# A change to a kernel

A Trainium2 kernel in raw Bass. Each change is traced through the code before it is run; then its result is given, and at the end why.

## The inputs

From the reference program:

~~~python
D_MODEL = 1024
BATCH = 1
SEQ = 512
DEPTH = 1
CHUNK = 64
D_MIX = D_MODEL
HEAD_DIM = 64
D_CONV = D_MIX // 2
D_SPATIAL = D_MIX - D_CONV
N_CONV_GROUPS = D_CONV // HEAD_DIM
N_SP_HEADS = D_SPATIAL // HEAD_DIM
N_MIX_HEADS = N_CONV_GROUPS + N_SP_HEADS
CONV_WIDTH = 3
SP_BLOCK = 128
D_IN = 3 * D_CONV + 2 * D_SPATIAL
N_EXPERTS = 16
N_EXPERT_GROUPS = 4
EXPERTS_PER_GROUP = N_EXPERTS // N_EXPERT_GROUPS
TOP_K = 2
D_EXPERT = D_MODEL // 2
N_ADA = 6
EPS = 1e-6
kernel_name = "hybrid_conv_gmlp_grouped_moe_adaln"
_drawn_inputs = setup_inputs
def setup_inputs(seed: int = 0) -> dict:
    key = jax.random.key(seed)
    ks = jax.random.split(key, 20)
    f32 = jnp.float32
    nrm = lambda k, shape, s: jax.random.normal(k, shape, f32) * s
    return {
        "x": nrm(ks[0], (BATCH, SEQ, D_MODEL), 1.0),
        "c": nrm(ks[1], (BATCH, D_MODEL), 1.0),
        "w_ada": nrm(ks[2], (DEPTH, D_MODEL, N_ADA * D_MODEL), 0.2 * D_MODEL ** -0.5),
        "b_ada": nrm(ks[3], (DEPTH, N_ADA * D_MODEL), 0.02),
        "norm1_g": 1.0 + nrm(ks[4], (DEPTH, D_MODEL), 0.02),
        "norm2_g": 1.0 + nrm(ks[5], (DEPTH, D_MODEL), 0.02),
        "w_in": nrm(ks[6], (DEPTH, D_MODEL, D_IN), D_MODEL ** -0.5),
        "conv_w": nrm(ks[7], (DEPTH, CONV_WIDTH, D_CONV), CONV_WIDTH ** -0.5),
        "conv_b": nrm(ks[8], (DEPTH, D_CONV), 0.02),
        "sp_norm_g": 1.0 + nrm(ks[9], (DEPTH, D_SPATIAL), 0.02),
        "sp_w": nrm(ks[10], (DEPTH, N_SP_HEADS, SP_BLOCK, SP_BLOCK), SP_BLOCK ** -0.5),
        "sp_b": 1.0 + nrm(ks[11], (DEPTH, N_SP_HEADS, SP_BLOCK), 0.02),
        "mix_out_g": 1.0 + nrm(ks[12], (DEPTH, D_MIX), 0.02),
        "w_out": nrm(ks[13], (DEPTH, D_MIX, D_MODEL), D_MIX ** -0.5),
        "router_w": nrm(ks[14], (D_MODEL, N_EXPERTS), D_MODEL ** -0.5),
        "router_b": nrm(ks[15], (N_EXPERTS,), 0.01),
        "exp_w_gate": nrm(ks[16], (DEPTH, N_EXPERTS, D_MODEL, D_EXPERT), D_MODEL ** -0.5),
        "exp_w_up": nrm(ks[17], (DEPTH, N_EXPERTS, D_MODEL, D_EXPERT), D_MODEL ** -0.5),
        "exp_w_down": nrm(ks[18], (DEPTH, N_EXPERTS, D_EXPERT, D_MODEL), D_EXPERT ** -0.5),
        "final_g": 1.0 + nrm(ks[19], (D_MODEL,), 0.02),
    }
def setup_inputs(seed=0):
    import zlib
    import numpy as np
    out = dict(_drawn_inputs(seed))
    spreads = {}
    factors = {'norm1_g': 8.0,
     'norm2_g': 7.048,
     'conv_b': 64.0,
     'sp_norm_g': 8.0,
     'sp_b': 8.0,
     'mix_out_g': 8.0,
     'router_b': 4.941,
     'final_g': 7.967}
    for name, (base, spread) in spreads.items():
        noise = np.random.default_rng([zlib.crc32(name.encode()), seed]).standard_normal(out[name].shape)
        drawn = base * np.exp(spread * noise) if base else spread * noise
        out[name] = __import__('jax').numpy.asarray(drawn.astype(out[name].dtype))
    for name, factor in factors.items():
        out[name] = (out[name] * factor).astype(out[name].dtype)
    return out
~~~

## The kernel

This version passes the check below. Parts that the changes do not touch are left out, as marked.

~~~python
from contextlib import ExitStack
import concourse.bass as bass
from concourse import mybir
ALU = mybir.AluOpType
ACT = mybir.ActivationFunctionType
F32 = mybir.dt.float32
F32R = mybir.dt.float32r
F16 = mybir.dt.float16
I32 = mybir.dt.int32
AX = mybir.AxisListType
P = 128
BANK = 512
EPS = 1e-6
BIG = 1e30
def trunk_kernel(nc, x, c, w_ada, b_ada, norm1_g, norm2_g, w_in, conv_w, conv_b, sp_norm_g, sp_w,
                 sp_b, mix_out_g, w_out, router_w, router_b, exp_w_gate, exp_w_up, exp_w_down,
                 final_g, out):
    _, SEQ, D = x.shape
    E = router_w.shape[1]
    F = exp_w_gate.shape[3]
    T = SEQ // P
    CAP_TILES = SEQ // P
    K = D // P
# ... lines 24 to 29 left out
    G = 4
# ... lines 31 to 40 left out
    FIRST_MOE_PIECE = 28
# ... lines 42 to 51 left out
    KB = 1024
    RING_AT = BASE
    SPLIT_AT = RING_AT + RING * UNIT * 4
    X_AT = SPLIT_AT + SLOTS * 2 * PIECE * 4
    HT_AT = X_AT + T * D * 4
    A_AT = HT_AT + 32 * KB
    B_AT, C_AT = A_AT + 8 * KB, A_AT + 16 * KB
    S_AT = A_AT + 24 * KB
    CONST_AT = S_AT + 6 * KB
    def at(name, offset, shape, dt):
        return nc.alloc_sbuf_tensor_at(name, shape, dt, offset=offset)
# ... lines 63 to 65 left out
    xs = at("xs", X_AT, [P, T, D], F32)
# ... lines 67 to 78 left out
    conv_std = at("conv_std", B_AT + 4 * KB, [P, SEQ], F32)
    conv_r = at("conv_r", B_AT + 6 * KB, [P, SEQ], F32)
    ones_row = at("ones_row", B_AT, [P, P], F32)
    g2_b = at("g2_b", C_AT, [P, D], F32)
    g1_b = at("g1_b", C_AT + 4 * KB, [P, D], F32)
    scale2_b = at("scale2_b", A_AT, [P, D], F32)
    shift2_b = at("shift2_b", A_AT + 4 * KB, [P, D], F32)
    h2_tok = at("h2_tok", B_AT, [P, 2, D], F32)
    wsT = at("wsT", S_AT, [P, H, P], F32)
    spg_b = at("spg_b", S_AT + 4 * KB, [P, DS], F32)
    ada1 = at("ada1", S_AT, [P, BANK], F32)
    ada2 = at("ada2", S_AT + 2 * KB, [P, BANK], F32)
    n2_row = at("n2_row", S_AT + 4 * KB, [P, BANK], F32)
    diag2 = at("diag2", S_AT, [P, T, P], F32)
    comb = at("comb", S_AT + 2 * KB, [P, T * E], F32)
    h2T = at("h2T", HT_AT, [P, K, SEQ], F32)
    xT_hi = at("xT_hi", HT_AT + 16 * KB, [P, K, P], F32R)
# ... lines 96 to 107 stand in the diff
        t = at(name, late[0], [parts, cols], dt)
        late[0] += -(-cols * (2 if dt == F16 else 4) // 32) * 32
        return t
    rankm = keep_late("rankm", T * E, F32)
    w_tok = keep_late("w_tok", 2 * T, F32)
    row_of = keep_late("row_of", 2 * T, I32)
    tok_of = keep_late("tok_of", E, I32)
    tok_now = keep_late("tok_now", 2, I32)
    slot_iota = keep_late("slot_iota", P, F32)
    tok_id = keep_late("tok_id", T, F16)
    over = keep_late("over", 64, I32)
    low_tri = keep_late("low_tri", P, F16)
    ones16 = keep_late("ones16", P, F16)
    rb_b = keep_late("rb_b", E, F32)
    mask16 = keep_late("mask16", T * E, F16)
    assert late[0] <= C_AT + 6 * KB
    head_ones4 = at("head_ones4", A_AT + 2 * KB, [P, P], F32)
# ... lines 125 to 142 left out
    ident = keep("ident", P)
# ... lines 144 to 153 left out
    with ExitStack() as ctx:
        bank = ctx.enter_context(nc.psum_tensor("bank", [P, 8, BANK], F32))
        def sem(name):
            return ctx.enter_context(nc.semaphore(name))
        h2_dram = nc.dram_tensor("h2_dram", [SEQ, D], F32).ap()
        y_dram = nc.dram_tensor("y_dram", [E * P, D], F32).ap()
        landed = [sem(f"unit_landed{s}") for s in range(RING)]
        x_in = [sem(f"x_in{t}") for t in range(T)]
        vec_in, ws_in, spg_in, n2_in, rw_in, rb_in, fin_in = map(sem, (
            "vectors_in", "w_s_in", "sp_gain_in", "norm2_row_in", "router_w_in", "router_b_in", "final_gain_in"))
        ada_b_in = [sem(f"ada_bias_in{q}") for q in range(3)]
        hi_ready, lo_pool, lo_dve, piece_used, ada_used = map(sem, (
            "hi_ready", "lo_by_pool", "lo_by_dve", "piece_used", "ada_unit_used"))
        step, pool_step = sem("dve_step"), sem("pool_step")
        consts, s_eps, s_ho, s_hones, s_expT, s_expand, s_ones, s_late = map(sem, (
            "identity_ready", "eps_ready", "head_ones_set", "head_ones_ready", "expand_turned", "expand_ready",
            "ones_row_ready", "late_constants"))
        s_vT, s_vcols, s_silu_c, s_ws_masked, s_wsT, s_wsT_sb = map(sem, (
# ... lines 172 to 178 stand in the diff
            "gelu_done", "v_squares", "v_rms", "v_normed", "c_ready", "v_mixed", "sp_gated"))
        s_z, s_spsq, s_spred, s_spstd, s_spn = map(sem, ("ch_ready", "sp_squares", "sp_sums", "sp_rms", "sp_normed"))
        s_y, s_ysq, s_nsum, s_nstd, s_rc, s_exp = map(sem, (
            "conv_y_ready", "conv_squares", "conv_sums", "conv_rms", "conv_r_ready", "conv_r_spread"))
        s_spT, s_sphi, s_yT = map(sem, ("sp_turned", "sp_hi_ready", "y_split"))
        s_adaq, s_bc, s_bcev, s_cols2, s_mod2 = map(sem, (
            "ada_rows_ready", "row_spread", "row_kept", "columns2_turned", "mod2_ready"))
        s_x1, s_sq2, s_std2, s_diag2, s_x2T, s_h2T, s_lgT, s_lgTs, s_lg, s_exp2 = map(sem, (
            "x1_ready", "x1_squares", "x1_rms", "diag2_ready", "x1_turned", "h2T_ready", "logits_done", "logits_kept",
            "logits_turned", "router_exp"))
        s_h2a, s_h2b = sem("h2_scaled"), sem("h2_shifted")
        s_h2st = [sem("h2_stored0"), sem("h2_stored1")]
        s_mask, s_rank, s_oh, s_idx, s_tok, s_route = map(sem, (
            "mask_ready", "rank_done", "onehot_ready", "tokens_found", "tok_of_ready", "routing_done"))
        gathered = [sem("tokens_gathered0"), sem("tokens_gathered1")]
        s_xrTh, s_xThi, s_xTlo, s_silu, s_act, s_fT, s_fThi, s_fTlo, s_yev = map(sem, (
            "tokens_turned", "xT_hi_ready", "xT_lo_ready", "silu_done", "act_ready", "act_turned", "fT_hi_ready",
            "fT_lo_ready", "outputs_kept"))
        ov_in, ov_h2_in, ov_pe, ov_dve, ov_silu, ov_over = map(sem, (
            "overflow_weights_in", "overflow_tokens_in", "overflow_pe", "overflow_dve", "overflow_silu", "overflow_over"))
        y_stored = [sem("outputs_stored0"), sem("outputs_stored1")]
        s_back = [sem(f"outputs_back{t}") for t in range(T)]
        s_t1, s_t2, s_sq3, s_t3, s_r3, s_t4, out_st = map(sem, (
            "x1_y1_added", "x2_ready", "x2_squares", "x2_rms", "x2_r_ready", "out_ready", "out_stored"))
        def rt(n):
# ... lines 204 to 210 stand in the diff
            if b < 3:
                eng.wait_ge(s_chunk, 3 * n + b + 1)
            else:
                eng.wait_ge(piece_used, 4 * n + 4)
# ... lines 215 to 219 left out
        def ada_third(u):
            return next((q for q in range(3) if ada_units[q] <= u < ada_units[q] + K), None)
        def chunk_unit(p):
            return chunk_units[p // 4] + (p % 4) // 2
        def moe_piece(h, n):
            return FIRST_MOE_PIECE + 8 + STEP_PIECES * h + n
# ... lines 226 to 232 left out
        def overflow(eng, tile, skip, before=None, expert=None):
            eng.wait_ge(s_route, 1)
# ... lines 235 to 252 left out
        def _(sp):
            def freed(u):
# ... lines 255 to 260 left out
                else:
                    n = 2 * (u - FIRST_MOE_UNIT) + 2
                    sp.wait_ge(lo_pool, FIRST_MOE_PIECE + pool_count(n))
# ... lines 264 to 308 left out
            def load_step(i, h, store=True):
                for n in range(STEP_UNITS):
                    sp.wait_ge(piece_used, i * (2 * STEP_PIECES) + (moe_piece(h, 2 * n + 1) + 1))
# ... lines 312 to 339 left out
            sp.dma_start(fin_b[:], final_g.rearrange("(a d) -> a d", a=1).broadcast_to([P, D])).then_inc(fin_in, 16)
# ... lines 341 to 345 left out
        def _(pool):
            nc.gpsimd.memset(ident[:], 0.0).then_inc(pool_step, 1)
            pool.wait_ge(pool_step, 1)
            nc.gpsimd.affine_select(out=ident[:], in_=ident[:], compare_op=ALU.not_equal, fill=1.0,
                                    base=0, pattern=[[-1, P]], channel_multiplier=1).then_inc(consts, 1)
            nc.gpsimd.memset(ada0[:], 0.0).then_inc(s_zeroed, 1)
# ... lines 352 to 355 left out
            def gather(e, parity, count, before=None):
                nc.gpsimd.tensor_copy(tok_now[:, parity:parity + 1], tok_of[:, bass.ds(e, 1)]).then_inc(pool_step, 1)
# ... lines 358 to 363 left out
            for p in range(FIRST_MOE_PIECE):
                if p == 14:
                    pool.wait_ge(s_mixed, 4)
                    nc.gpsimd.memset(ada1[:], 0.0).then_inc(s_zeroed, 1)
                    nc.gpsimd.memset(ada2[:], 0.0).then_inc(s_zeroed, 1)
                low(p, p + 1)
            pool.wait_ge(s_x1, 2 * T)
            nc.gpsimd.iota(slot_iota[:], pattern=[[1, P]], base=0, channel_multiplier=0,
                           allow_small_or_imprecise_dtypes=True).then_inc(s_late, 1)
            nc.gpsimd.iota(tok_id[:], pattern=[[P, T]], base=0, channel_multiplier=1,
                           allow_small_or_imprecise_dtypes=True).then_inc(s_late, 1)
            nc.gpsimd.memset(ones16[:], 1.0).then_inc(s_late, 1)
            pool.wait_ge(s_late, 3)
            nc.gpsimd.affine_select(out=low_tri[:], in_=ones16[:], compare_op=ALU.is_gt, fill=0.0,
                                    base=0, pattern=[[1, P]], channel_multiplier=-1).then_inc(s_late, 1)
            for t in range(T):
                pool.wait_ge(s_h2a, t + 1)
                nc.gpsimd.tensor_tensor(h2_tok[:, t % 2, :], h2_tok[:, t % 2, :], shift2_b[:], ALU.add).then_inc(s_h2b, 1)
                pool.wait_ge(s_h2b, t + 1)
                pool.dma_start(h2_dram[t * P:(t + 1) * P, :], h2_tok[:, t % 2, :]).then_inc(s_h2st[t % 2], 16)
# ... lines 384 to 394 stand in the diff
                def low_of(n):
                    low(moe_piece(h, n), i * 24 + (moe_piece(h, n) + 1))
                if fetch:
# ... lines 398 to 413 left out
            pool.wait_ge(s_route, 1)
# ... lines 415 to 422 left out
        def _(act_e):
# ... lines 424 to 428 left out
            for t in range(T):
                act_e.dma_start(xs[:, t, :], x[0, t * P:(t + 1) * P, :]).then_inc(x_in[t], 16)
            act_e.dma_start(spg_b[:], sp_norm_g.broadcast_to([P, DS])).then_inc(spg_in, 16)
            act_e.wait_ge(s_vcols, 1)
            nc.scalar.activation(vcols[:, 0:K], vcols[:, 0:K], ACT.Silu).then_inc(s_silu_c, 1)
            act_e.wait_ge(s_eps, 1)
            for t in range(T):
                act_e.wait_ge(x_in[t], 16)
                nc.scalar.activation(square1[:], xs[:, t, :], ACT.Square, accum_out=ss1[:, t:t + 1]).then_inc(s_sq1, 1)
                act_e.wait_ge(s_sq1, t + 1)
            nc.scalar.activation(ss1, ss1, ACT.Sqrt, bias=epsc, scale=1.0 / D).then_inc(s_std1, 1)
            def high(p, u, i=0):
                if p % 2 == 0:
                    act_e.wait_ge(landed[u % RING], i * 16 + 16 * (u // RING + 1))
                if not (isinstance(i, int) and p < SLOTS):
                    act_e.wait_ge(piece_used, i * 24 + (p - SLOTS + 1))
# ... lines 445 to 448 left out
            act_e.wait_ge(s_zeroed, 1)
# ... lines 450 to 477 left out
            act_e.wait_ge(s_zeroed, 3)
# ... lines 479 to 483 left out
            for t in range(T):
                nc.scalar.activation(bank[:, 4 + t, :], u_tok[:, t, :], ACT.Square).then_inc(s_spsq, 1)
# ... lines 486 to 489 left out
            for t in range(CT):
                act_e.wait_ge(s_y, t + 1)
                nc.scalar.activation(y_sq[:, t, :], y_conv[:, t, :], ACT.Square).then_inc(s_ysq, 1)
# ... lines 493 to 500 left out
            for n, dst in enumerate((g1_b, scale2_b, g2_b, shift2_b)):
# ... lines 502 to 504 left out
                                         ACT.Copy).then_inc(s_bcev, 1)
                if n == 1:
                    high1(24)
# ... lines 508 to 525 stand in the diff
                high1(p)
            act_e.wait_ge(s_lg, 1)
            nc.scalar.activation(rt(0), bank[:, 1, 0:T * E], ACT.Exp, scale=-1.0).then_inc(s_exp2, 1)
            high1(31)
# ... lines 530 to 536 left out
            def silu(parity, count):
                act_e.wait_ge(piece_used, count)
# ... lines 539 to 569 left out
            for t in range(T):
                act_e.wait_ge(s_t2, t + 1)
                nc.scalar.activation(out_sb[:, t, :], xs[:, t, :], ACT.Square, accum_out=ss1[:, t:t + 1]).then_inc(s_sq3, 1)
# ... lines 573 to 575 left out
        def _(dve):
            v = nc.vector
            chain = [0]
            def link(ins):
                chain[0] += 1
                ins.then_inc(step, 1)
                dve.wait_ge(step, chain[0])
# ... lines 583 to 592 left out
            v.tensor_scalar(vcols[:, ADA_COL + K:NV], vcols[:, ADA_COL + K:NV], 1.0, None, ALU.add).then_inc(s_vcols, 1)
# ... lines 594 to 602 left out
            dve.wait_ge(consts, 1)
            for t in range(T):
                v.tensor_scalar(diag1[:, t, :], ident[:], r1[:, t:t + 1], None, ALU.mult).then_inc(s_diag1, 1)
            dve.wait_ge(ada_used, 8)
            dve.wait_ge(s_zeroed, 1)
# ... lines 608 to 612 left out
            v.tensor_tensor(mod1[:].rearrange("p (r j) -> p r j", r=4), turned_rows(4),
                            vcols[:, ADA_COL:NV].rearrange("p (r j) -> p r j", r=4), ALU.add).then_inc(s_mod1, 1)
            dve.wait_ge(s_mod1, 1)
            v.tensor_tensor(mod1[:, 8:16], mod1[:, 8:16], vcols[:, N1_COL:N1_COL + 8], ALU.mult).then_inc(s_mod1, 1)
# ... lines 617 to 627 left out
            for t in range(T):
                v.scalar_tensor_tensor(out=v_tok[:, t, :], in0=v_tok[:, t, :], scalar=rv[:, t:t + 1], in1=spg_b[:],
                                       op0=ALU.mult, op1=ALU.mult).then_inc(s_vn, 1)
            dve.wait_ge(s_gelu, 2 * T)
            for h in range(H):
# ... lines 633 to 635 left out
                v.scalar_tensor_tensor(out=u_h, in0=s_h, scalar=vcols[:, SPB_COL + h:SPB_COL + h + 1], in1=u_h,
                                       op0=ALU.add, op1=ALU.mult).then_inc(s_gated, 1)
            for t in range(T):
                dve.wait_ge(s_spsq, t + 1)
                v.tensor_reduce(ssp[:, t * H:(t + 1) * H], bank[:, 4 + t, :].rearrange("p (h d) -> p h d", h=H),
                                AX.X, ALU.add).then_inc(s_spred, 1)
            dve.wait_ge(s_spstd, 1)
            link(v.reciprocal(rsp, ssp))
            for t in range(T):
                y_h = u_tok[:, t, :].rearrange("p (h d) -> p h d", h=H)
                v.tensor_tensor(y_h, y_h, rsp[:, t * H:(t + 1) * H].rearrange("p (h o) -> p h o", o=1).broadcast_to([P, H, HD]),
                                ALU.mult).then_inc(s_spn, 1)
            dve.wait_ge(ada_b_in[1], 64)
            dve.wait_ge(ada_used, 16)
            for j in range(4):
                r = slice(32 * j, 32 * j + 1)
                v.tensor_tensor(ada1[r, :], ada1[r, :], bank[r, 7, :], ALU.add).then_inc(s_adaq, 1)
            for t in range(CT):
                dve.wait_ge(s_c, t + 1)
                wait_bank(dve, 3, t)
                v.tensor_tensor(z[:, t, :], z[:, t, :], bank[:, t, :], ALU.mult).then_inc(s_z, 1)
# ... lines 657 to 663 left out
            for t in range(CT):
                wait_bank(dve, 4, t)
                v.tensor_tensor(y_conv[:, t, :], y_conv[:, t, :], bank[:, 4 + t, :], ALU.mult).then_inc(s_y, 1)
            for m in range(4):
                dve.wait_ge(s_sphi, m + 1)
                v.scalar_tensor_tensor(out=hT_lo[:, 4 + m, :], in0=bank[:, m, :],
                                       scalar=vcols[:, MIX_COL + 4 + m:MIX_COL + 5 + m],
                                       in1=hT_hi[:, 4 + m, :].bitcast(F32), op0=ALU.mult, op1=ALU.subtract).then_inc(s_yT, 1)
            v.memset(ones_row[:], 1.0).then_inc(s_ones, 1)
            dve.wait_ge(s_nstd, 1)
            v.reciprocal(conv_r[:], conv_std[:]).then_inc(s_rc, 1)
# ... lines 675 to 677 left out
            for j in range(4):
                r = slice(32 * j, 32 * j + 1)
                v.tensor_tensor(ada2[r, :], ada2[r, :], bank[r, 5, :], ALU.add).then_inc(s_adaq, 1)
            dve.wait_ge(s_adaq, 8)
            for j in range(2):
                r = slice(32 * j, 32 * j + 1)
                v.scalar_tensor_tensor(out=ada2[r, :], in0=ada2[r, :], scalar=1.0, in1=n2_row[r, :],
                                       op0=ALU.add, op1=ALU.mult).then_inc(s_adaq, 1)
            for t in range(CT):
                dve.wait_ge(s_exp, t + 1)
                link(v.scalar_tensor_tensor(out=y_conv[:, t, :], in0=y_conv[:, t, :],
                                            scalar=vcols[:, MIX_COL + t:MIX_COL + t + 1], in1=bank[:, t, :],
                                            op0=ALU.mult, op1=ALU.mult))
                link(v.tensor_copy(hT_hi[:, t, :], y_conv[:, t, :]))
                v.tensor_tensor(hT_lo[:, t, :], y_conv[:, t, :], hT_hi[:, t, :].bitcast(F32), ALU.subtract).then_inc(s_yT, 1)
# ... lines 693 to 698 stand in the diff
                cols = slice(half * BANK, (half + 1) * BANK)
                for t in range(T):
                    b = t + 4 * (1 - half)
                    wait_bank(dve, 5 + half, t)
                    link(v.tensor_tensor(bank[:, b, :], bank[:, b, :], g1_b[:, cols], ALU.mult))
                    v.tensor_tensor(xs[:, t, cols], xs[:, t, cols], bank[:, b, :], ALU.add).then_inc(s_x1, 1)
            dve.wait_ge(s_cols2, 2)
            dve.wait_ge(s_bcev, 8)
            for t in range(T):
                dve.wait_ge(s_std2, t + 1)
                link(v.reciprocal(r2[:, t:t + 1], ss2[:, t:t + 1]))
                v.tensor_scalar(diag2[:, t, :], ident[:], r2[:, t:t + 1], None, ALU.mult).then_inc(s_diag2, 1)
            for t in range(T):
                if t >= 2:
# ... lines 713 to 733 stand in the diff
            link(v.tensor_tensor(half_of(9), pair[:, :, :, 0], pair[:, :, :, 1], ALU.max))
            link(v.tensor_tensor(half_of(10), pair[:, :, :, 0], pair[:, :, :, 1], ALU.min))
            def g1(n):
                return routing[:, n, 0:T * G]
# ... lines 738 to 741 left out
            link(v.tensor_tensor(g1(11), g1(11), g1(12), ALU.add))
            def first_highest(values, idx, width, tmp, one):
                m = routing[:, tmp, 0:T]
                mb = m.rearrange("p (t o) -> p t o", o=1).broadcast_to([P, T, width])
                cand = r4(tmp + 1, width)
                link(v.tensor_reduce(m, values, AX.X, ALU.max))
                link(v.tensor_tensor(cand, values, mb, ALU.is_equal))
                link(v.scalar_tensor_tensor(out=cand, in0=cand, scalar=-2.0 * E, in1=idx, op0=ALU.mult, op1=ALU.add))
                link(v.tensor_reduce(m, cand, AX.X, ALU.min))
                link(v.tensor_tensor(one, cand, mb, ALU.is_equal))
            in_group = r4(14, G)
            first_highest(r4(11, G), gidx, G, 15, in_group)
            link(v.tensor_scalar(r4(17, G), in_group, BIG, -BIG, ALU.mult, ALU.add))
            gm = routing[:, 14, 0:T * G].rearrange("p (g o) -> p g o", o=1).broadcast_to([P, T * G, 4])
            gp = routing[:, 17, 0:T * G].rearrange("p (g o) -> p g o", o=1).broadcast_to([P, T * G, 4])
            link(v.tensor_tensor(rt(3).rearrange("p (g o) -> p g o", o=4), rt(2).rearrange("p (g o) -> p g o", o=4), gm, ALU.mult))
            link(v.tensor_tensor(rt(3).rearrange("p (g o) -> p g o", o=4), rt(3).rearrange("p (g o) -> p g o", o=4), gp, ALU.add))
            first_highest(S1, eidx, E, 15, oh1)
            link(v.scalar_tensor_tensor(out=S2, in0=oh1, scalar=-3 * BIG, in1=S1, op0=ALU.mult, op1=ALU.add))
            first_highest(S2, eidx, E, 15, oh2)
# ... lines 762 to 785 stand in the diff
                                ALU.subtract).then_inc(lo_dve, 1)
            def low_static(ns):
# ... lines 788 to 824 stand in the diff
                    v.tensor_tensor(xT_lo[:, 4 * half:4 * half + 4, :], bank_k(4 + half),
                                    xT_hi[:, 4 * half:4 * half + 4, :].bitcast(F32), ALU.subtract).then_inc(s_xTlo, 1)
            def act_low(count):
                dve.wait_ge(s_fThi, count)
                v.tensor_tensor(fT_lo[:], bank_k(4), fT_hi[:].bitcast(F32), ALU.subtract).then_inc(s_fTlo, 1)
            def gated_act(parity, count, used):
                dve.wait_ge(s_silu, count)
                dve.wait_ge(piece_used, used)
                v.tensor_tensor(act[:, parity, :], act[:, parity, :], bank[:, 2 * parity + 1, :], ALU.mult).then_inc(s_act, 1)
            def keep_outputs(parity, used, stored=None):
                if stored is not None:
                    dve.wait_ge(y_stored[parity], stored)
                dve.wait_ge(piece_used, used)
                for half in range(2):
                    cols = slice(half * BANK, (half + 1) * BANK)
                    v.tensor_tensor(y_rows[:, parity, cols], bank[:, 6 + half, :], g2_b[:, cols], ALU.mult).then_inc(s_yev, 1)
# ... lines 841 to 846 stand in the diff
                    low(moe_piece(0, n), moe_piece(0, n) + 1)
            def dve_step_of(i, h, turn=True, keep=True, stored=True):
                def low_of(n):
# ... lines 850 to 883 left out
            def ov_dve_tile(e, j, tile):
# ... lines 885 to 887 left out
                v.tensor_scalar(ov_rank[:], ov_rank[:], -float(P), None, ALU.add).then_inc(ov_dve, 1)
                dve.wait_ge(ov_dve, base + 1)
                for t in range(T):
                    v.tensor_scalar(ov_pick[:, t, :], slot_iota[:], ov_rank[:, t:t + 1], None, ALU.is_equal).then_inc(ov_dve, 1)
# ... lines 892 to 894 left out
                for t in range(T):
                    v.tensor_scalar(ov_pick[:, t, :], ov_pick[:, t, :], ov_comb[:, t:t + 1], None, ALU.mult).then_inc(ov_dve, 1)
                dve.wait_ge(ov_pe, pe_base + 2)
                dve.wait_ge(ov_silu, tile + 1)
                v.tensor_tensor(ov_act[:], ov_act[:], bank[:, 3, :], ALU.mult).then_inc(ov_dve, 1)
# ... lines 900 to 904 left out
                for half in range(2):
                    cols = slice(half * BANK, (half + 1) * BANK)
                    v.tensor_tensor(ov_y[:, cols], bank[:, 6 + half, :], g2_b[:, cols], ALU.mult).then_inc(ov_dve, 1)
                dve.wait_ge(ov_pe, pe_base + 6)
                v.tensor_tensor(xs[:].rearrange("p t (h n) -> p (t h) n", h=2), xs[:].rearrange("p t (h n) -> p (t h) n", h=2),
                                bank[:], ALU.add).then_inc(ov_dve, 1)
            overflow(dve, ov_dve_tile, (ov_dve, OV_TILES * OV_DVE + 2), None, ov_expert)
            v.memset(over_f[0:1, 1:2], 0.0).then_inc(ov_over, 1)
            def finish(t):
                dve.wait_ge(s_t3, t + 1)
                nc.vector.reciprocal(r1[:, t:t + 1], ss1[:, t:t + 1]).then_inc(s_r3, 1)
# ... lines 916 to 918 left out
                nc.vector.scalar_tensor_tensor(out=out_sb[:, t, :], in0=xs[:, t, :], scalar=r1[:, t:t + 1], in1=fin_b[:],
                                               op0=ALU.mult, op1=ALU.mult).then_inc(s_t4, 1)
            for t in range(T):
                dve.wait_ge(s_back[t], 32)
                for c in range(2):
                    v.scalar_tensor_tensor(out=xs[:, t, :], in0=y_back[:, t, c, :], scalar=w_tok[:, c * T + t:c * T + t + 1],
                                           in1=xs[:, t, :], op0=ALU.mult, op1=ALU.add).then_inc(s_t1 if c == 0 else s_t2, 1)
# ... lines 926 to 931 left out
        def _(pe):
            mm = nc.tensor.matmul
            pe.wait_ge(consts, 1)
            pe.wait_ge(vec_in, 16 * 8)
            nc.tensor.transpose(bank[:, 6, 0:NV], vrows[0:NV, :], ident[0:NV, 0:NV]).then_inc(s_vT, 1)
            pe.wait_ge(s_hones, 1)
            nc.tensor.transpose(bank[:, 3, 0:P], head_ones4[:], ident[:]).then_inc(s_expT, 1)
# ... lines 939 to 952 left out
            def turn_x(k, diag):
                for t in range(T):
                    m = mm(bank[:, k, t * P:(t + 1) * P], xs[:, t, k * P:(k + 1) * P], diag[:, t, :], start=True, stop=True)
                return m
            def in_ada0(k):
# ... lines 958 to 963 left out
                if k in (5, 6):
                    pe.wait_ge(s_diag1, T)
                    pe.wait_ge(s_expand, 1)
                    for kk in range(2 * k - 10, 2 * k - 8):
                        turn_x(kk, diag1).then_inc(s_xT, 1)
# ... lines 969 to 986 left out
            def chunk(n, first_bank, by_token, k_order=range(8), between=None):
                for q in range(4):
# ... lines 989 to 1005 left out
                    m.then_inc(piece_used, 1)
# ... lines 1007 to 1009 left out
            pe.wait_ge(s_hT, K)
# ... lines 1011 to 1041 left out
            for t in range(CT):
                mm(bank[:, t, :], expand[32 * t:32 * t + 32, :], conv_r[32 * t:32 * t + 32, :], start=True, stop=True).then_inc(s_exp, 1)
            rows = ((ada1, 0), (ada2, 0), (ada2, 64), (ada1, 64))
            def spread(n):
                src, r = rows[n]
                for half in range(2):
                    q = slice(r + 32 * half, r + 32 * half + 1)
                    mm(bank[:, (2 * n + half) % 4, :], ones_row[q, :], src[q, :], start=True, stop=True).then_inc(s_bc, 1)
# ... lines 1050 to 1062 left out
                    turn_ada(ada1, 0).then_inc(s_cols2, 1)
                    turn_ada(ada2, 1).then_inc(s_cols2, 1)
            pe.wait_ge(s_adaq, 8)
            pe.wait_ge(s_nstd, 1)
# ... lines 1067 to 1086 stand in the diff
                for s in range(t + 1):
                    mm(bank[:, 2, t * E:(t + 1) * E], low_tri[:] if s == t else ones16[:], mask16[:, s * E:(s + 1) * E],
                       start=(s == 0), stop=(s == t))
# ... lines 1090 to 1102 stand in the diff
                    m = nc.tensor.transpose(bank[:, 4 + k // 4, (k % 4) * P:(k % 4 + 1) * P],
                                            x_rows[:, parity, k * P:(k + 1) * P], ident[:])
                    if k == 3:
                        m.then_inc(s_xrTh, 1)
                m.then_inc(s_xrTh, 1)
            def in_proj(h, i, ns, first_bank):
                for q, n in enumerate(ns):
                    p = moe_piece(h, n) if h >= 0 else FIRST_MOE_PIECE + n
# ... lines 1111 to 1115 left out
                    elif on_pool(n):
                        pe.wait_ge(lo_pool, FIRST_MOE_PIECE + pool_count(n + 1))
# ... lines 1118 to 1123 left out
                    m.then_inc(piece_used, 1)
# ... lines 1125 to 1129 left out
            def out_proj(ps, waits):
                for k, p in enumerate(ps):
# ... lines 1132 to 1135 left out
                    m.then_inc(piece_used, 1)
# ... lines 1137 to 1229 left out
~~~

## The check

Each version is built for the chip and then run in the instruction-level simulator with its race detector on. The run must end, and the outputs must be finite and agree with the reference within bounds. A version can fail by a data race, a semaphore race, a deadlock, NaN or inf, wrong values, a read of memory that it has not written, or a refusal by the build. The simulator fills memory that was never written with NaN and refuses most reads of bytes that still belong to an earlier tile.

## Change 1, to the kernel above

~~~diff
--- before.py
+++ after.py
@@ -96,12 +96,14 @@
     xT_lo = at("xT_lo", HT_AT + 20 * KB, [P, K, P], F32R)
     fT_hi = at("fT_hi", HT_AT + 24 * KB, [P, KF, P], F32R)
     fT_lo = at("fT_lo", HT_AT + 26 * KB, [P, KF, P], F32R)
-    rw = at("rw", HT_AT + 28 * KB, [P, K, E], F32)
-    lgT = at("lgT", C_AT + 6 * KB, [E, SEQ], F32)
+    rw = at("rw", S_AT + 4 * KB, [P, K, 32], F32)
+    fold = at("fold", S_AT + 5 * KB, [P, 32], F32)
+    lgT = at("lgT", C_AT + 6 * KB, [P, SEQ], F32)
     act = at("act", HT_AT, [P, 2, F], F32)
     x_rows = at("x_rows", A_AT, [P, 2, D], F32)
     y_rows = at("y_rows", B_AT, [P, 2, D], F32)
     onehot = at("onehot", HT_AT + 12 * KB, [P, 2, T, P], F16)
+    tok_val = at("tok_val", HT_AT + 11 * KB, [P, 2, T * E], F16)
     routing = at("routing", HT_AT + 4 * KB, [P, 28, T * E], F32)
     late = [C_AT + 4 * KB]
     def keep_late(name, cols, dt, parts=P):
@@ -172,7 +174,8 @@
             "vectors_turned", "vectors_ready", "silu_c_ready", "w_s_masked", "w_s_turned", "w_s_ready"))
         s_sq1, s_std1, s_diag1, s_xT, s_ada_row, s_cols, s_mod1 = map(sem, (
             "x_squares", "x_rms", "diag1_ready", "x_turned", "ada0_row_ready", "columns_turned", "mod1_ready"))
-        s_zeroed = sem("ada_zeroed")
+        s_zeroed, s_fold, s_tokval = map(sem, ("ada_zeroed", "router_constants", "token_values_ready"))
+        s_counts = sem("expert_counts_kept")
         s_modded, s_hT = sem("h_modulated"), sem("h_split")
         s_chunk = sem("chunk_bank_done")
         s_gelu, s_vsq, s_vstd, s_vn, s_c, s_mixed, s_gated = map(sem, (
@@ -204,7 +207,7 @@
             return routing[:, n, :]
         def bank_k(b):
             return bank[:, b, :].rearrange("p (k n) -> p k n", n=P)
-        row_f, over_f = routing[:, 23, 0:2 * T], routing[:, 24, :]
+        row_f, over_f, place_f = routing[:, 23, 0:2 * T], routing[:, 24, :], routing[:, 25, 0:2 * T]
         def turned_rows(b):
             return bank[:, b, :].rearrange("p (j r z) -> p r j z", r=4, z=32)[:, :, :, 0]
         def wait_bank(eng, n, b):
@@ -384,11 +387,10 @@
             low(FIRST_MOE_PIECE + 2, FIRST_MOE_PIECE + 3)
             for b in range(2):
                 pool.wait_ge(s_h2st[b], 32)
+            pool.wait_ge(s_tok, 1)
             for e in range(2):
-                pool.wait_ge(s_tok, e + 1)
                 gather(e, e, e)
             low(FIRST_MOE_PIECE + 5, FIRST_MOE_PIECE + 6)
-            pool.wait_ge(s_tok, E)
             pool.wait_ge(s_xrTh, 2)
             gather(2, 0, 2)
             def pool_step_of(i, h, fetch=True):
@@ -508,18 +510,18 @@
                     high1(25)
             high1(26)
             high1(27)
-            act_e.wait_ge(piece_used, FIRST_MOE_PIECE)
-            act_e.dma_start(rw[:], router_w.rearrange("(k p) e -> p k e", p=P)).then_inc(rw_in, 16)
+            act_e.wait_ge(s_fold, 2)
+            act_e.dma_start(rw[:, :, 0:E], router_w.rearrange("(k p) e -> p k e", p=P)).then_inc(rw_in, 16)
             for t in range(T):
                 act_e.wait_ge(s_x1, T + t + 1)
-                nc.scalar.activation(bank[:, 6:8, :].rearrange("p a b -> p (a b)"), xs[:, t, :], ACT.Square,
+                nc.scalar.activation(h2_tok[:, t % 2, :], xs[:, t, :], ACT.Square,
                                      accum_out=ss2[:, t:t + 1]).then_inc(s_sq2, 1)
                 act_e.wait_ge(s_sq2, t + 1)
                 nc.scalar.activation(ss2[:, t:t + 1], ss2[:, t:t + 1], ACT.Sqrt, bias=epsc,
                                      scale=1.0 / D).then_inc(s_std2, 1)
             act_e.dma_start(rb_b[:], router_b.rearrange("(a e) -> a e", a=1).broadcast_to([P, E])).then_inc(rb_in, 16)
-            for k in range(K):
-                act_e.wait_ge(s_x2T, k + 1)
+            for n, k in enumerate((4, 5, 6, 7, 0, 1, 2, 3)):
+                act_e.wait_ge(s_x2T, n + 1)
                 nc.scalar.activation(h2T[:, k, :], bank[:, k, :], ACT.Identity, bias=mod2[:, k:k + 1],
                                      scale=mod2[:, 8 + k:9 + k]).then_inc(s_h2T, 1)
             for p in range(28, 31):
@@ -693,6 +695,9 @@
             dve.wait_ge(s_cols2, 2)
             v.tensor_copy(mod2[:, 0:8].rearrange("p (r j) -> p r j", r=2), turned_rows(0)[:, 2:4, :]).then_inc(s_mod2, 1)
             v.tensor_copy(mod2[:, 8:16].rearrange("p (r j) -> p r j", r=2), turned_rows(1)[:, 0:2, :]).then_inc(s_mod2, 1)
+            v.memset(rw[:], 0.0).then_inc(s_fold, 1)
+            dve.wait_ge(consts, 1)
+            v.tensor_reduce(fold[:], ident[:].rearrange("p (j e) -> p e j", j=4), AX.X, ALU.add).then_inc(s_fold, 1)
             for half in range(2):
                 if half == 0:
                     dve.wait_ge(s_bcev, 2)
@@ -713,21 +718,21 @@
                     dve.wait_ge(s_h2st[t % 2], 16)
                 v.scalar_tensor_tensor(out=h2_tok[:, t % 2, :], in0=xs[:, t, :], scalar=r2[:, t:t + 1], in1=scale2_b[:],
                                        op0=ALU.mult, op1=ALU.mult).then_inc(s_h2a, 1)
+            dve.wait_ge(s_late, 4)
+            eidx, gidx = (routing[:, n, 0:T * m].rearrange("p (t e) -> p t e", t=T) for n, m in ((20, E), (21, G)))
+            link(v.tensor_scalar(eidx, slot_iota[:, 0:E].rearrange("p (o e) -> p o e", o=1).broadcast_to([P, T, E]), 1.0, None, ALU.mult))
+            link(v.tensor_copy(gidx, eidx[:, :, 0:G]))
             dve.wait_ge(s_lgT, 1)
-            v.tensor_copy(lgT[:], bank[0:E, 0, :]).then_inc(s_lgTs, 1)
+            v.tensor_copy(lgT[:], bank[:, 4, :]).then_inc(s_lgTs, 1)
             def r4(n, m=E):
                 return routing[:, n, 0:T * m].rearrange("p (t e) -> p t e", t=T)
             scores, sel, S1, S2, oh1, oh2, M = r4(1), r4(2), r4(3), r4(4), r4(5), r4(6), r4(7)
-            eidx, gidx, rowbase = r4(20), r4(21, G), r4(22)
+            rowbase = r4(22)
             dve.wait_ge(s_exp2, 1)
             link(v.tensor_scalar(rt(8), rt(0), 1.0, None, ALU.add))
             link(v.reciprocal(rt(1), rt(8)))
             dve.wait_ge(rb_in, 16)
             link(v.tensor_tensor(sel, scores, rb_b[:].rearrange("p (o e) -> p o e", o=1).broadcast_to([P, T, E]), ALU.add))
-            dve.wait_ge(s_late, 4)
-            link(v.tensor_scalar(eidx, slot_iota[:, 0:E].rearrange("p (o e) -> p o e", o=1).broadcast_to([P, T, E]), 1.0, None, ALU.mult))
-            link(v.tensor_scalar(rowbase, eidx, float(P), None, ALU.mult))
-            link(v.tensor_copy(gidx, eidx[:, :, 0:G]))
             pair = rt(2).rearrange("p (g a b) -> p g a b", a=2, b=2)
             def half_of(n):
                 return routing[:, n, 0:2 * T * G].rearrange("p (g a) -> p g a", a=2)
@@ -762,24 +767,20 @@
             link(v.tensor_tensor(M, oh1, oh2, ALU.add))
             v.tensor_copy(mask16[:], rt(7)).then_inc(s_mask, 1)
             for n, one in enumerate((oh1, oh2)):
-                link(v.tensor_tensor(r4(15), one, scores, ALU.mult))
-                link(v.tensor_reduce(routing[:, 18, n * T:(n + 1) * T], r4(15), AX.X, ALU.add))
-            link(v.tensor_tensor(routing[:, 19, 0:T], routing[:, 18, 0:T], routing[:, 18, T:2 * T], ALU.add))
-            link(v.reciprocal(routing[:, 19, T:2 * T], routing[:, 19, 0:T]))
-            for n in range(2):
-                link(v.tensor_tensor(w_tok[:, n * T:(n + 1) * T], routing[:, 18, n * T:(n + 1) * T], routing[:, 19, T:2 * T], ALU.mult))
+                v.tensor_tensor(tok_val[:, n, :].rearrange("p (t e) -> p t e", t=T), one,
+                                tok_id[:].rearrange("p (t o) -> p t o", o=1).broadcast_to([P, T, E]), ALU.mult).then_inc(s_tokval, 1)
             dve.wait_ge(s_rank, 1)
             link(v.scalar_tensor_tensor(out=rt(15), in0=bank[:, 2, 0:T * E], scalar=1.0, in1=rt(7), op0=ALU.add, op1=ALU.mult))
             link(v.tensor_scalar(rankm[:], rt(15), -1.0, None, ALU.add))
-            def onehots(e):
-                if e >= 2:
-                    dve.wait_ge(s_idx, e - 1)
+            v.tensor_copy(over_f[0:1, 16:32], bank[0:1, 2, T * E:T * E + E]).then_inc(s_counts, 1)
+            for n, one in enumerate((oh1, oh2)):
+                link(v.tensor_tensor(r4(15), one, rankm[:].rearrange("p (t e) -> p t e", t=T), ALU.mult))
+                link(v.tensor_reduce(place_f[:, n * T:(n + 1) * T], r4(15), AX.X, ALU.add))
                 for t in range(T):
-                    v.tensor_scalar(onehot[:, e % 2, t, :], slot_iota[:], rankm[:, t * E + e:t * E + e + 1], None,
+                    v.tensor_scalar(onehot[:, n, t, :], slot_iota[:], place_f[:, n * T + t:n * T + t + 1], None,
                                     ALU.is_equal).then_inc(s_oh, 1)
-            def tokens(e):
-                dve.wait_ge(s_idx, e + 1)
-                v.tensor_copy(tok_of[:, e:e + 1], bank[:, 3 + 4 * (e % 2), 0:1]).then_inc(s_tok, 1)
+            dve.wait_ge(s_idx, 1)
+            v.tensor_copy(tok_of[:], bank[:, 3, 0:E]).then_inc(s_tok, 1)
             def low(p, ready):
                 dve.wait_ge(hi_ready, ready)
                 v.tensor_tensor(w_lo[:, p % SLOTS, :], raw_of(p), w_hi[:, p % SLOTS, :].bitcast(F32),
@@ -788,37 +789,7 @@
                 for n in ns:
                     if not on_pool(n):
                         low(FIRST_MOE_PIECE + n, FIRST_MOE_PIECE + n + 1)
-            onehots(0)
-            onehots(1)
-            tokens(0)
-            tokens(1)
             low_static(range(0, 4))
-            for e in range(2, E):
-                onehots(e)
-                tokens(e)
-            for n, one in enumerate((oh1, oh2)):
-                link(v.tensor_tensor(r4(15 + n), one, w_tok[:, n * T:(n + 1) * T].rearrange("p (t o) -> p t o", o=1)
-                                     .broadcast_to([P, T, E]), ALU.mult))
-            link(v.tensor_tensor(comb[:], rt(15), rt(16), ALU.add))
-            link(v.tensor_scalar(rt(17), rankm[:], float(P), None, ALU.is_lt))
-            link(v.tensor_tensor(rt(15), rankm[:], rt(22), ALU.add))
-            link(v.tensor_tensor(rt(15), rt(15), rt(17), ALU.mult))
-            for n, one in enumerate((oh1, oh2)):
-                link(v.tensor_tensor(r4(16), one, r4(15), ALU.mult))
-                link(v.tensor_reduce(row_f[:, n * T:(n + 1) * T], r4(16), AX.X, ALU.add))
-                link(v.tensor_tensor(r4(16), one, r4(17), ALU.mult))
-                link(v.tensor_reduce(routing[:, 18, n * T:(n + 1) * T], r4(16), AX.X, ALU.add))
-                link(v.tensor_tensor(w_tok[:, n * T:(n + 1) * T], w_tok[:, n * T:(n + 1) * T],
-                                     routing[:, 18, n * T:(n + 1) * T], ALU.mult))
-            link(v.tensor_copy(row_of[:], row_f))
-            link(v.tensor_copy(over_f[0:1, 16:32], bank[0:1, 2, T * E:T * E + E]))
-            link(v.tensor_reduce(over_f[0:1, 0:1], over_f[0:1, 16:32], AX.X, ALU.max))
-            link(v.tensor_scalar(over_f[0:1, 0:1], over_f[0:1, 0:1], -float(P), 0.0, ALU.add, ALU.max))
-            link(v.memset(over_f[0:1, 1:16], 0.0))
-            for j in (2, 3):
-                link(v.tensor_scalar(over_f[0:1, 16 * j:16 * j + 16], over_f[0:1, 16:32], -float(P * j), 0.0, ALU.add, ALU.max))
-            link(v.tensor_scalar(over_f[0:1, 16:32], over_f[0:1, 16:32], -float(P), 0.0, ALU.add, ALU.max))
-            v.tensor_copy(over[0:1, :], over_f[0:1, 0:64]).then_inc(s_route, 1)
             def turned_low(count):
                 for half in range(2):
                     dve.wait_ge(s_xThi, count + half)
@@ -841,6 +812,37 @@
             turned_low(1)
             low_static(range(4, 8))
             gated_act(0, 1, FIRST_MOE_PIECE + 8)
+            for n, one in enumerate((oh1, oh2)):
+                link(v.tensor_tensor(r4(15), one, scores, ALU.mult))
+                link(v.tensor_reduce(routing[:, 18, n * T:(n + 1) * T], r4(15), AX.X, ALU.add))
+            link(v.tensor_tensor(routing[:, 19, 0:T], routing[:, 18, 0:T], routing[:, 18, T:2 * T], ALU.add))
+            link(v.reciprocal(routing[:, 19, T:2 * T], routing[:, 19, 0:T]))
+            for n in range(2):
+                link(v.tensor_tensor(w_tok[:, n * T:(n + 1) * T], routing[:, 18, n * T:(n + 1) * T], routing[:, 19, T:2 * T], ALU.mult))
+            for n, one in enumerate((oh1, oh2)):
+                link(v.tensor_tensor(r4(15 + n), one, w_tok[:, n * T:(n + 1) * T].rearrange("p (t o) -> p t o", o=1)
+                                     .broadcast_to([P, T, E]), ALU.mult))
+            link(v.tensor_tensor(comb[:], rt(15), rt(16), ALU.add))
+            link(v.tensor_scalar(rowbase, eidx, float(P), None, ALU.mult))
+            link(v.tensor_scalar(rt(17), rankm[:], float(P), None, ALU.is_lt))
+            link(v.tensor_tensor(rt(15), rankm[:], rt(22), ALU.add))
+            link(v.tensor_tensor(rt(15), rt(15), rt(17), ALU.mult))
+            for n, one in enumerate((oh1, oh2)):
+                link(v.tensor_tensor(r4(16), one, r4(15), ALU.mult))
+                link(v.tensor_reduce(row_f[:, n * T:(n + 1) * T], r4(16), AX.X, ALU.add))
+                link(v.tensor_tensor(r4(16), one, r4(17), ALU.mult))
+                link(v.tensor_reduce(routing[:, 18, n * T:(n + 1) * T], r4(16), AX.X, ALU.add))
+                link(v.tensor_tensor(w_tok[:, n * T:(n + 1) * T], w_tok[:, n * T:(n + 1) * T],
+                                     routing[:, 18, n * T:(n + 1) * T], ALU.mult))
+            link(v.tensor_copy(row_of[:], row_f))
+            dve.wait_ge(s_counts, 1)
+            link(v.tensor_reduce(over_f[0:1, 0:1], over_f[0:1, 16:32], AX.X, ALU.max))
+            link(v.tensor_scalar(over_f[0:1, 0:1], over_f[0:1, 0:1], -float(P), 0.0, ALU.add, ALU.max))
+            link(v.memset(over_f[0:1, 1:16], 0.0))
+            for j in (2, 3):
+                link(v.tensor_scalar(over_f[0:1, 16 * j:16 * j + 16], over_f[0:1, 16:32], -float(P * j), 0.0, ALU.add, ALU.max))
+            link(v.tensor_scalar(over_f[0:1, 16:32], over_f[0:1, 16:32], -float(P), 0.0, ALU.add, ALU.max))
+            v.tensor_copy(over[0:1, :], over_f[0:1, 0:64]).then_inc(s_route, 1)
             turned_low(3)
             for n in range(4):
                 if not on_pool(n):
@@ -1067,20 +1069,28 @@
             chunk(5, 4, True, [4, 5, 6, 7, 0, 1, 2, 3], in_o0)
             pe.wait_ge(s_mod2, 2)
             chunk(6, 0, True, [4, 5, 6, 7, 0, 1, 2, 3])
+            def turn_tile(t, ks, **inc):
+                for k in ks:
+                    m = mm(bank[:, k, t * P:(t + 1) * P], xs[:, t, k * P:(k + 1) * P], diag2[:, t, :], start=True, stop=True)
+                    if t == T - 1:
+                        m.then_inc(s_x2T, 1)
+            for t in range(T - 1):
+                pe.wait_ge(s_diag2, t + 1)
+                turn_tile(t, range(4, 8))
             pe.wait_ge(s_x1, 2 * T)
-            pe.wait_ge(s_sq2, T)
+            for t in range(T - 1):
+                turn_tile(t, range(0, 4))
             pe.wait_ge(s_diag2, T)
-            for k in range(K):
-                turn_x(k, diag2).then_inc(s_x2T, 1)
+            turn_tile(T - 1, (4, 5, 6, 7, 0, 1, 2, 3))
             pe.wait_ge(rw_in, 16)
-            for k in range(K):
-                pe.wait_ge(s_h2T, k + 1)
-                m = mm(bank[0:E, 0, :], rw[:, k, :], h2T[:, k, :], start=(k == 0), stop=(k == K - 1))
+            for n, k in enumerate((4, 5, 6, 7, 0, 1, 2, 3)):
+                pe.wait_ge(s_h2T, n + 1)
+                m = mm(bank[32 * (k % 4):32 * (k % 4) + 32, 4, :], rw[:, k, :], h2T[:, k, :], start=(n < 4), stop=(n >= 4))
             m.then_inc(s_lgT, 1)
             pe.wait_ge(s_lgTs, 1)
-            pe.wait_ge(s_h2T, 2)
-            for t in range(T):
-                m = nc.tensor.transpose(bank[:, 1, t * E:(t + 1) * E], lgT[:, t * P:(t + 1) * P], ident[0:E, 0:E])
+            pe.wait_ge(s_h2T, K)
+            for t in range(T):
+                m = mm(bank[:, 1, t * E:(t + 1) * E], lgT[:, t * P:(t + 1) * P], fold[:, 0:E], start=True, stop=True)
             m.then_inc(s_lg, 1)
             pe.wait_ge(s_mask, 1)
             for t in range(T):
@@ -1090,13 +1100,12 @@
             for s in range(T):
                 m = mm(bank[:, 2, T * E:T * E + E], ones16[:], mask16[:, s * E:(s + 1) * E], start=(s == 0), stop=(s == T - 1))
             m.then_inc(s_rank, 1)
-            for e in range(E):
-                pe.wait_ge(s_oh, 4 * e + 4)
-                if e >= 2:
-                    pe.wait_ge(s_tok, e - 1)
-                for t in range(T):
-                    m = mm(bank[:, 3 + 4 * (e % 2), 0:1], onehot[:, e % 2, t, :], tok_id[:, t:t + 1], start=(t == 0), stop=(t == T - 1))
-                m.then_inc(s_idx, 1)
+            pe.wait_ge(s_tokval, 2)
+            for n in range(2 * T):
+                pe.wait_ge(s_oh, n + 1)
+                c, t = divmod(n, T)
+                m = mm(bank[:, 3, 0:E], onehot[:, c, t, :], tok_val[:, c, t * E:(t + 1) * E], start=(n == 0), stop=(n == 2 * T - 1))
+            m.then_inc(s_idx, 1)
             def turn_rows(parity, count):
                 pe.wait_ge(gathered[parity], count)
                 for k in range(K):
~~~

### Trace

**Step 1. Hunks in order.**
- Layout: `rw` moves to `S_AT + 4 * KB` and widens to 32 columns. `fold` is new at `S_AT + 5 * KB`, `lgT` grows to 128 partitions, and `tok_val` is new at `HT_AT + 11 * KB`.
- Semaphores `s_fold`, `s_tokval` and `s_counts` are new. `place_f` is routing row 25.
- Pool: one wait `s_tok >= 1` replaces the waits per expert.
- Scalar: the `rw` load waits for `s_fold`. Square writes `h2_tok` in place of banks 6 and 7. The h2T order becomes 4..7, 0..3.
- Vector: `rw` memset and `fold` reduce; `eidx` and `gidx` move ahead of `dve.wait_ge(s_lgT, 1)`; `lgT` copies bank 4; token finding is by choice; the weight and row arithmetic moves later.
- Tensor: `turn_tile`, router matmuls into four quadrants of bank 4, a `fold` matmul in place of transposes, and a single index group in bank 3.

**Step 2. Do the moved tables overlap live bytes?**
`rw` takes 8 * 32 * 4 = 1024 B, S_AT + 4096 to 5120; `fold` takes 128 B after it. Both lie over `n2_row` and `spg_b` (S_AT + 4096 to 6144). Their printed readers are the Vector instructions on `v_tok` and `ada2`. The memset follows `s_cols2 >= 2`, which the turning of ada2 raises. Those rows are finished by then, although some of the waits on that path are left out. `wsT` is 4 KB and ends at S_AT + 4096, `diag2` ends at S_AT + 2048, and `comb` is 256 B above that. No overlap remains.

`lgT` is C_AT + 6144 to 8192, over the upper half of `g1_b`, whose last reads are the `link`ed multiplies earlier on Vector. `tok_val` is 256 B at HT_AT + 11264. Routing spans 28 * 256 = 7168 B, HT_AT + 4096 to 11264, and `onehot` starts at 12288. These new tables do not touch each other.

**Step 3. Does the fold give the router logits?**
`fold[p, e]` sums `ident[p, 32*j + e]` over j, so it is 1 where p mod 32 equals e. Matmul n=0 (k=4) writes bank 4, partitions 0..31; n=3 writes 96..127; n=4 (k=0) adds onto quadrant 0; n=7 ends quadrant 3. `start=(n < 4)` opens each quadrant once. The Trainium skill's PSUM page says a first matmul clears only the quadrants it writes, so the four groups are independent. Columns 16..31 of `rw` are zero by the memset, and the load waits for `s_fold >= 2`, so `rw_in` also covers `fold`. The final product sums the four partial rows. The arithmetic holds.

Bank 4 is first overwritten after `s_h2T >= 1`, and the first Scalar read is of bank 4 (k=4). Bank 1 waits for `s_h2T >= K`. Neither collides.

**Step 4. Turning tile by tile.**
`turn_tile(0, range(4, 8))` waits for `s_diag2 >= 1`. Vector emits diag2 after all the x1 additions, and `s_std2 >= 1` passed through Scalar's `s_x1 >= T + 1`, so banks 4..7 and tile 0 of xs are ready. Banks 0..3 are written after `s_x1 >= 2 * T`. With t=3 the eight matmuls each raise `s_x2T` in the order Scalar consumes: 4 first at 1, 7 at 4, 3 at 8. Dropping `s_sq2` goes with Square leaving the banks.

Square into `h2_tok[:, t % 2, :]`: Vector writes those slots after `s_std2 >= 4`, and Scalar waits on `s_sq2` between its own reuses. That is closed by those waits.

**Step 5. `eidx` and `gidx` ahead of the `s_lgT` wait: which bytes?**
`eidx` is `routing[:, 20, ...]`: offset HT_AT + 4096 + 20 * 256 = HT_AT + 9216, 256 B long. `gidx` is row 21, HT_AT + 9472, 64 B long.

`h2T = at("h2T", HT_AT, [P, K, SEQ], F32)` takes 8 * 2048 B, HT_AT to HT_AT + 16384. Slice k=4 is HT_AT + 8192 to 10240. Both tables therefore lie inside `h2T[:, 4, :]`, at columns 256..319 and 320..335, which are tokens of tile 2.

Is that slice live at this point? Scalar writes it with `nc.scalar.activation(h2T[:, k, :], bank[:, k, :], ...)` for n=0, k=4, after `s_x2T >= 1`. Tensor reads it in the first router matmul after `s_h2T >= 1`. Only after the eighth matmul does `s_lgT` rise.

**Step 6. Does anything order Vector's write with those accesses?**
Vector's last waits on other engines before the write are: `s_std2` up to 4 in the diag2 loop; in the h2_tok loop `dve.wait_ge(s_h2st[t % 2], 16)` for t = 2 and 3; then `dve.wait_ge(s_late, 4)`.
- `s_h2st` comes from Pool's stores, behind `s_h2b` and `s_h2a`, which come from Vector itself.
- `s_late` comes from Pool's iotas, memset and select, behind `s_x1 >= 2 * T`.
- `s_std2 >= 4` comes from Scalar before its `rb_b` load and before the h2T loop.

None of them descends from `s_h2T`, `s_x2T` or `s_lgT`. In the other direction Scalar's h2T write waits on `s_x2T`, which needs `s_diag2 >= 4`, an event before the `eidx` write on Vector. So Vector's write and Scalar's write of the same bytes are unordered, as are Vector's write and Tensor's read. In the earlier text these lines followed `dve.wait_ge(s_lgT, 1)` and `s_exp2`, which supplied the order.

In time, Vector is delayed by two DRAM stores, so Scalar may well write k=4 first and the matmul may read it first. That changes only whether values suffer: if Scalar comes last, `eidx` is destroyed; if Vector lands before the matmul, the logits of tile 2 go wrong. The missing order is the same on every schedule.

**Step 7. Token finding, briefly.**
`place_f[:, n*T + t]` is the rank of the n-th choice of tile t's tokens. `onehot` writes raise `s_oh` 1..8, and Tensor's trips n=0, 4, 7 wait for 1, 5, 8 with (c, t) = (0,0), (1,0), (1,3). `tok_val` holds token ids up to 511, exact in fp16. Ranks of 128 or more match no slot. Bank 3 is one group of 16 columns, read after `s_idx >= 1`. Eight onehot slots exist for eight writes, so no slot is reused.

The Vector read of `place_f` straight after it is protected by `link`. `s_counts` is waited for before `over_f` row 16..32 is reduced. The deferred arithmetic reads rows 1, 5, 6 and 20, and `act` ends at HT_AT + 4096, below them. Pool's gathers wait for `s_tok >= 1`, matching its single increment.

**Step 8. Weighing.**
One fault stands: the writes of `eidx` and `gidx` into `h2T[:, 4, :]`, with no order against Scalar's write and Tensor's read. The race detector should meet it there, before any output can be compared. Wrong values are possible on some schedules but rank behind. The forecast is a data race in SBUF.

Verdict before the run: it fails with a data race (chance of passing: 4 in 100).

### Result

The version failed with a data race.

~~~text
RaceCondition: Single-core race (core 0)
WRITE(routing_93) without proper synchronization with prior op READ(h2T_80) which is PE instruction #895, but this WRITE is only synchronized with PE instructions through #862.
Prior Instruction I-3148 :  PE Matmult wait:S[h2T_ready]>=1 out=[dt.float32@bank_set+2048:[[4096, 32], [1, 512]]] in=[dt.float32@h2T_80_set+2048:[[4096, 128], [1, 512]], dt.float32@rw_85_set+128:[[256, 128], [1, 32]]] start_tensor_calc=True stop_tensor_calc=False tile_size=(128, 32) tile_position=(0, 0) 
Current Instruction I-1540 : DVE TensorScalarPtr wait:S[late_constants]>=4 out=[dt.float32@routing_93_set+1280:[[1792, 128], [1, 64]]] in=[dt.float32@slot_iota_99_set:[[128, 128], [0, 4], [1, 16]], 1] op0=AluOpType.mult reverse0=False op1=AluOpType.bypass reverse1=False apply_transpose=False is_tensor_scalar_addr=False is_scalar_tensor_tensor=False is_tensor_tensor_scan=False negate_second_output=False  update:S[dve_step]++1
~~~

## Trying a fix

Steps 5 and 6 found it. WRITE(routing_93), I-1540, is the `eidx` write on DVE, waiting only for late_constants; READ(h2T_80), I-3148, is PE's k=4 router matmul. DVE covers PE through #862, short of #895. The repair is `s_lgT` before both table writes.

~~~diff
--- before.py
+++ after.py
@@ -719,10 +719,10 @@
                 v.scalar_tensor_tensor(out=h2_tok[:, t % 2, :], in0=xs[:, t, :], scalar=r2[:, t:t + 1], in1=scale2_b[:],
                                        op0=ALU.mult, op1=ALU.mult).then_inc(s_h2a, 1)
+            dve.wait_ge(s_lgT, 1)
+            v.tensor_copy(lgT[:], bank[:, 4, :]).then_inc(s_lgTs, 1)
             dve.wait_ge(s_late, 4)
             eidx, gidx = (routing[:, n, 0:T * m].rearrange("p (t e) -> p t e", t=T) for n, m in ((20, E), (21, G)))
             link(v.tensor_scalar(eidx, slot_iota[:, 0:E].rearrange("p (o e) -> p o e", o=1).broadcast_to([P, T, E]), 1.0, None, ALU.mult))
             link(v.tensor_copy(gidx, eidx[:, :, 0:G]))
-            dve.wait_ge(s_lgT, 1)
-            v.tensor_copy(lgT[:], bank[:, 4, :]).then_inc(s_lgTs, 1)
             def r4(n, m=E):
                 return routing[:, n, 0:T * m].rearrange("p (t e) -> p t e", t=T)
~~~

`s_lgT` rises on the eighth router matmul, after Tensor has waited for every Scalar write of `h2T`, so both table writes follow all accesses to those bytes. They still precede the `s_exp2` wait and their readers. No count or address changes, and `s_lgT` is raised without Vector's `s_late` wait or its two table writes, so no cycle arises. The remaining risk is a second fault behind this one, in left-out waits on `s_tok` or in the deferred routing arithmetic. Chance of passing: 84 in 100.

The patched version passed the check.

The pass confirms that the race is gone and that no second fault followed in the simulator; the patched version was not run on a chip. The patch cures the fault. It gives up the hoist of the two table writes ahead of the `s_lgT` wait, but keeps them ahead of the `s_exp2` wait. Separate bytes for the tables would keep the hoist: `rw`'s old place, `HT_AT + 28 * KB`, is a likely choice.

## Why change 1 failed

The rule is that of the Trainium skill's architecture overview: engines synchronise only through semaphores, and unsynchronised access to the same memory is a real hazard. Before the change `s_lgT` and `s_exp2` stood ahead of these lines. Results on a chip could therefore be wrong: a Vector write that lands between Scalar's write and the matmul's read would spoil tile 2's logits. That is not run.

The trace in hindsight. The forecast of a data race was right, and steps 5 and 6 decided it. The run confirms the pair with Tensor's read; the pair with Scalar's write and those of `gidx` stay unconfirmed, though `s_lgT` orders them too.

Step 7 has a slip: "`over_f` row 16..32 is reduced" should be columns 16 to 31 of routing row 24. Step 6 has another: it says that `s_h2b` and `s_h2a` come from Vector, but `s_h2b` is raised by Pool's own addition of `shift2_b`, which waits for Vector's `s_h2a`; neither follows the matmul, so the conclusion stands. Step 2 admitted that waits on the ada path are left out. The patched version's pass gives no objection to the fold, the tile turning and the token finding, which it keeps.

To carry over. When an instruction is moved ahead of a wait in a kernel with hand-placed buffers, compute the byte range it writes and check that the waits still in front of it follow the last read and the last write of every earlier buffer sharing those bytes.
